# A change to a kernel

A Trainium2 kernel in Tile. Each change is traced through the code before it is run; then its result is given, and at the end why.

## The inputs

From the reference program:

~~~python
D_MODEL = 1024
BATCH = 1
SEQ = 256
DEPTH = 2
GRID_W = 64
CTX_LEN = 256
EPS = 1e-6
ROPE_THETA = 10000.0
Q_BLOCK = 128
FOURIER_WIDTH = D_MODEL // 4
FOURIER_GROUPS = 4
FOURIER_GROUP_DIM = FOURIER_WIDTH // FOURIER_GROUPS
DIFF_WIDTH = D_MODEL - FOURIER_WIDTH
DIFF_HEAD_DIM = 64
DIFF_V_DIM = 2 * DIFF_HEAD_DIM
DIFF_HEADS = DIFF_WIDTH // DIFF_V_DIM
IN_WIDTH_EVEN = 3 * DIFF_WIDTH + FOURIER_WIDTH
ATTN_SCALE = DIFF_HEAD_DIM ** -0.5
LAMBDA_STD = 0.1
CONV_WIDTH = 31
D_FF = -(-8 * D_MODEL // (3 * 256)) * 256
N_A_LAYERS = DEPTH // 2
N_B_LAYERS = DEPTH - N_A_LAYERS
D_RNN = D_MODEL
RG_HEADS = 4
RG_BLOCK = D_RNN // RG_HEADS
CONV_W = 4
RG_C = 8.0
HEAD_DIM = 128
N_HEADS = D_MODEL // HEAD_DIM
D_ATT = N_HEADS * HEAD_DIM
MOBA_BLOCK = 256
MOBA_TOPK = 3
Q_CHUNK = 16
NEG_INF = -1e30
_drawn_inputs = setup_inputs
def setup_inputs(seed=0):
    out = dict(first_inputs(seed))
    for name, value in second_inputs(seed + 1).items():
        if name != "x":
            out[name + "_2"] = value
    return out
def setup_inputs(seed=0):
    import zlib
    import numpy as np
    out = dict(_drawn_inputs(seed))
    spreads = {}
    factors = {'ev_lambda_q2': 8.0,
     'od_pw1_b': 8.0,
     'od_dw_b': 6.042,
     'od_ln_g': 3.55,
     'od_ln_b': 7.726,
     'od_pw2_b': 5.187,
     'norm_g_2': 5.685,
     'rg_conv_b_2': 7.574,
     'rg_b_a_2': 8.0,
     'rg_b_x_2': 8.0,
     'kv_norm_g_2': 8.0,
     'kv_mod_b_2': 8.0,
     'final_norm_g_2': 2.795}
    for name, (base, spread) in spreads.items():
        noise = np.random.default_rng([zlib.crc32(name.encode()), seed]).standard_normal(out[name].shape)
        drawn = base * np.exp(spread * noise) if base else spread * noise
        out[name] = jnp.asarray(drawn.astype(out[name].dtype))
    for name, factor in factors.items():
        out[name] = (out[name] * factor).astype(out[name].dtype)
    return out
~~~

## The kernel

This version passes the check below. Parts that the changes do not touch are left out, as marked.

~~~python
import math
from contextlib import ExitStack, contextmanager
import numpy as np
import concourse.bacc as bacc
import concourse.bass as bass
import concourse.tile as tile
from concourse import mybir
from concourse.bass_utils import run_bass_kernel_spmd
F32 = mybir.dt.float32
F32R = mybir.dt.float32r
AF = mybir.ActivationFunctionType
OP = mybir.AluOpType
AX = mybir.AxisListType
D = 1024
KT = 8
S = 256
FF = 2816
NF = FF // 256
EPS = 1e-6
HD = 6
TAPS = 31
HALO = TAPS // 2
# ... lines 23 to 37 left out
def _constants():
# ... lines 39 to 60 left out
    sc = np.zeros((128, 128), np.float32)
# ... lines 62 to 72 left out
    cb = np.concatenate([perm, cos, sin, ct, st, cc, sc, one_col], axis=1)
# ... lines 74 to 76 left out
NCB = 1984
# ... lines 78 to 84 left out
class Weights:
    RAW = 3
    def __init__(self, rawp, hlp, load, split):
        self.rawp, self.load_, self.split_ = rawp, load, split
        self.slots = [("h", hlp)] * 5
        self.chunks, self.raws, self.halves, self.held = [], {}, {}, []
        self.loaded = self.done = self.used = 0
    def add(self, kind, src):
        self.chunks.append((kind, src))
    def load(self, n=1):
        while n and self.loaded < min(len(self.chunks), self.done // 2 + self.RAW):
            raw = self.rawp.tile([128, 2048], F32, name="raw", tag="raw")
# ... lines 97 to 100 left out
    def ahead(self, n=9):
        while n and self.slots and self.done < 2 * self.loaded:
            c, j = divmod(self.done, 2)
            kind = self.chunks[c][0]
            raw = self.raws[c]
# ... lines 106 to 111 left out
            hi, lo = [slot[1].tile([128, a, 1024 // a], F32R, name=slot[0] + t, tag=slot[0] + t) for t in ("hi", "lo")]
# ... lines 113 to 119 left out
    def get(self, n=1):
        self.slots += self.held
        self.load(self.RAW)
        self.ahead()
        out = [self.halves.pop(self.used + i) for i in range(n)]
        self.held = [x[2] for x in out]
        self.used += n
        return [x[:2] for x in out]
def body(ctx, tc, A):
    nc = tc.nc
    V, ACT, G, SP, PE = nc.vector, nc.scalar, nc.gpsimd, nc.sync, nc.tensor
    ET = mybir.EngineType
    ctx.enter_context(tc.manual_schedule(engines={ET.PE, ET.SP}))
    consts = ctx.enter_context(tc.tile_pool(name="consts", bufs=1))
    rawp = ctx.enter_context(tc.tile_pool(name="rawp", bufs=3))
    hlp = ctx.enter_context(tc.tile_pool(name="hlp", bufs=5))
    mvp = ctx.enter_context(tc.tile_pool(name="mvp", bufs=3))
    wk = ctx.enter_context(tc.tile_pool(name="wk", bufs=2))
    psm = ctx.enter_context(tc.tile_pool(name="psm", bufs=3, space=bass.MemoryType.PSUM))
    psa = ctx.enter_context(tc.tile_pool(name="psa", bufs=4, space=bass.MemoryType.PSUM))
    psv = ctx.enter_context(tc.tile_pool(name="psv", bufs=1, space=bass.MemoryType.PSUM))
# ... lines 141 to 144 left out
    xT = consts.tile([128, KT, S], F32, name="xT")
# ... lines 146 to 149 left out
    def cview(name):
        o, n = COLS[name]
        return cols[:, o:o + n]
# ... lines 153 to 157 left out
    eps = consts.tile([128, 1], F32, name="eps")
# ... lines 159 to 161 left out
    def mm_tile():
        return psm.tile([128, 512], F32, name="mm", tag="mm")
    def acc_tile():
        return psa.tile([128, 512], F32, name="acc", tag="acc")
    def tmp(name="t", w=256, pool=None, bufs=2):
        return (pool or wk).tile([128, w], F32, name=name, tag=f"{name}{w}", bufs=bufs)
    sc = consts.tile([128, 24], F32, name="sc")
# ... lines 169 to 174 left out
    class mv:
# ... lines 176 to 178 left out
        tiles = {}
        acc = None
# ... lines 181 to 229 left out
    def mod(name):
        if SEG[name] not in mv.ready:
            flush()
        assert SEG[name] in mv.ready, name
        return mods[:, SEG[name]]
    def pump(n):
        for _ in range(n):
            w, s, q = mv_next("pe")
            if q == 0:
                flush()
                mv.ps = psv.tile([128, 256], F32, name="mvps", tag="mvps")
            o = 0 if s < 12 else 16
            for kk in range(2):
                k = 2 * q + kk
                st = st0[:, k] if s < 2 else sc[:, o + k:o + k + 1].to_broadcast([128, 32])
                for g in range(4):
                    PE.matmul(mv.ps[32 * g:32 * g + 32], st, w[:, kk, 256 * g:256 * g + 256],
                              start=(k == 0), stop=(k == KT - 1), skip_group_check=True, tile_position=(0, 32 * g))
            mv_done()
            if q == 3:
                ps = mv.ps
                mv.todo.append(lambda: mv_finish(s, ps))
    def dve_tick(n):
        for _ in range(n):
            if mv.used >= len(mv.chunks) or mv.chunks[mv.used][0] != "dve":
                return
            w, s, q = mv_next("dve")
            kk, half = divmod(mv.op, 2)
            k = 2 * q + kk
            o = 0 if s < 12 else 16
            c = sc[:, o + k:o + k + 1]
            cs = slice(512 * half, 512 * half + 512)
            if k == 0 and half == 0:
                flush()
                mv.acc = mv.accp()
            with later():
                if k == 0:
                    V.tensor_scalar(mv.acc[:, cs], w[:, kk, cs], c, None, op0=OP.mult)
                else:
                    V.scalar_tensor_tensor(out=mv.acc[:, cs], in0=w[:, kk, cs], scalar=c, in1=mv.acc[:, cs],
                                           op0=OP.mult, op1=OP.add)
            mv.op = (mv.op + 1) % 4
            if mv.op == 0:
                mv_done()
                if q == 3:
                    def sums(acc=mv.acc, s=s):
                        ps = psv.tile([128, 256], F32, name="mvps", tag="mvps")
                        for g in range(4):
                            PE.matmul(ps[32 * g:32 * g + 32], ones[:, 0:32], acc[:, 256 * g:256 * g + 256],
                                      start=True, stop=True, skip_group_check=True, tile_position=(0, 32 * g))
                        mv_finish(s, ps)
                    mv.todo += [lambda: None] * mv.lag + [sums]
    crit = []
    @contextmanager
    def later():
        with ExitStack() as st:
            for i in crit:
                st.enter_context(tc.issue_after(i))
            yield
    def gain(name, scale, g):
        t = consts.tile([128, KT], F32, name=name)
        V.scalar_tensor_tensor(out=t, in0=scale, scalar=1.0, in1=g, op0=OP.add, op1=OP.mult)
        return t
# ... lines 293 to 299 left out
    W = Weights(rawp, hlp, load, split)
# ... lines 301 to 306 left out
    def add_ffn(l):
        for f in range(NF + 1):
            if f < NF:
                W.add("cols", A[f"w13_{l}"][2 * f])
                W.add("cols", A[f"w13_{l}"][2 * f + 1])
            if f:
                W.add("down", A[f"w2_{l}"][f - 1])
    add_ffn(0)
    for name, n in (("pw1", 8), ("pw2", 4)):
        for c in range(n):
            W.add("cols", A[name][c])
    add_ffn(1)
    for c in range(4):
        W.add("cols", A["rg_w_in"][c])
    W.add("cols", A["rg_w_a"])
    W.add("cols", A["rg_w_x"])
    for c in range(4):
        W.add("cols", A["rg_w_in"][4 + c])
    for c in range(4):
        W.add("cols", A["rg_w_out"][c])
    for c in range(4):
        W.add("cols", A["w_k"][c])
    for c in range(4):
        W.add("cols", A["att_w_in"][c])
    for c in range(4):
        W.add("rows", A["w_v"][c])
        W.add("cols", A["att_w_in"][4 + c])
    for c in range(4):
# ... lines 335 to 341 stand in the diff
        PE.matmul(ps, hi[:, k], rl, start=False, stop=False, skip_group_check=True)
        PE.matmul(ps, lo[:, k], rh, start=False, stop=last, skip_group_check=True)
    def mm3(pss, whls, xhl, ks=range(KT), xs=None, bank=1, before=None):
        n = len(ks)
        for i, k in enumerate(ks):
            if before:
                before(k)
            for b, (ps, whl) in enumerate(zip(pss, whls)):
                mm3k(ps, whl, xhl, k, k, i == 0 and b % bank == 0, i == n - 1, xs)
    def hilo(hi, lo, t, bias=None):
        if bias is None:
            a = ACT.activation(hi, t, AF.Copy)
            b = V.tensor_tensor(out=lo, in0=t, in1=hi, op=OP.subtract)
        else:
# ... lines 356 to 363 stand in the diff
            crit.clear()
            pss = [(acc_tile() if n + i < (4 if before else 3) else mm_tile())[:, 0:256] for i in range(m)]
            mm3(pss, ws, hl, ks, before=before if n == 0 else None)
            for i in range(m):
                evac(n + i, pss[i])
                if hook:
                    hook(n + i)
            tick()
            n += m
    class Sums:
        def __init__(self, n=1, dve=0, weights=None, to=None):
            self.ps = mm_tile()
            self.n, self.pend, self.count, self.at, self.dve, self.acc = n, [], 0, 0, dve, None
            self.w, self.to = weights, to
        def add(self, *ts):
            if self.count < self.dve:
                if self.acc is None:
                    self.acc = ts
                else:
                    to = self.acc if self.to is None else self.to
                    for o, a, t in zip(to, self.acc, ts):
                        V.tensor_tensor(out=o, in0=a, in1=t, op=OP.add)
                    self.acc = to
                if self.count == self.dve - 1:
                    self.pend.append(self.acc)
            else:
                self.pend.append(ts)
            self.count += 1
        def square(self, x):
            sq = tmp("sa", bufs=2) if self.count == 0 and self.dve else tmp("sq", bufs=4)
            ACT.activation(sq, x, AF.Square)
            self.add(sq)
        def pe(self):
            last = KT - max(self.dve - 1, 0) - 1
            for ts in self.pend:
                for i, t in enumerate(ts):
                    for j in range(2):
                        o = self.ps[:, 2 * i + j:2 * i + j + 1] if self.w is None else self.ps[:, j:j + 3:2]
                        r = onesd[:, 0:1] if self.w is None else self.w[:, self.at]
                        PE.matmul(o, t[:, 128 * j:128 * j + 128], r,
# ... lines 404 to 415 stand in the diff
        return wk.tile([128, n], F32, name="sm", tag=f"sm{n}", bufs=4)
# ... lines 417 to 465 stand in the diff
                first = f == 0 and j == 0
                fin = last and j == 1
                gh, gl = ghl[0][:, j], ghl[1][:, j]
                PE.matmul(o, hi[:, n], gh, start=(first and n % 2 == 0), stop=False, skip_group_check=True)
                PE.matmul(o, hi[:, n], gl, start=False, stop=False, skip_group_check=True)
                PE.matmul(o, lo[:, n], gh, start=False, stop=fin, skip_group_check=True)
                if last and i % 4 == 3:
                    sums.pe()
# ... lines 474 to 479 stand in the diff
            gl = fp.tile([128, 2, 256], F32R, name="gl", tag="gl", bufs=2)
            def evac(j, ps):
                s = tmp("fs")
                ACT.activation(s, ps[:, 0:256], AF.Silu)
                g = tmp("fg")
# ... lines 485 to 496 stand in the diff
                crit.clear()
            else:
                for j in range(2):
                    ws = W.get(2)
                    ps = mm_tile()
                    mm3([ps[:, 0:256]], ws[0:1], hl)
                    mm3([ps[:, 256:512]], ws[1:2], hl)
                    evac(j, ps)
                    tick()
                    hook()
            if f == NF - 1:
                preload(AF.Sqrt)
            if prev is not None:
                down(*prev)
# ... lines 511 to 528 stand in the diff
            G.dma_start(fw[r:r + 64, g // 2, r:r + 64], A["fw"][g])
        G.memset(qz, 0.0)
        cT = vsb.rearrange("p a b -> p (a b)")[:, 0:2048].rearrange("p (k s) -> p k s", k=KT)
        xr = ksb[:, 2:6].rearrange("p a b -> p (a b)").rearrange("p (k s) -> p k s", k=KT)
        SP.dma_start(cT, A["cT"])
        mv_load()
        sx, sx2 = Sums(1, KT), Sums(1, KT)
        for k in range(KT):
            sx.square(xT[:, k])
        rx = rstd(sx)
        for k in range(KT):
            sx2.square(cT[:, k])
        pump(1)
        rc = rstd(sx2, 1)
        pump(1)
        with ExitStack() as p0:
            cxp = p0.enter_context(tc.tile_pool(name="cxp", bufs=1))
            hh = cxp.tile([128, KT, 512], F32R, name="h0hi")
            hl_ = cxp.tile([128, KT, 512], F32R, name="h0lo")
            pump(1)
            flush()
            gx = gain("gx", mod("a0.sc1"), cview("mix_g0"))
            gc = gain("gc", modc[:, 1], cview("mix_g0"))
            for k in range(KT):
                V.scalar_tensor_tensor(out=cT[:, k], in0=cT[:, k], scalar=gc[:, k:k + 1], in1=rc,
                                       op0=OP.mult, op1=OP.mult)
                V.scalar_tensor_tensor(out=xr[:, k], in0=xT[:, k], scalar=gx[:, k:k + 1], in1=rx,
# ... lines 556 to 564 left out
            lam = l0.tile([128, 1], F32, name="lam")
            V.scalar_tensor_tensor(out=lam, in0=le[:, 0:1], scalar=0.2, in1=le[:, 1:2], op0=OP.add, op1=OP.subtract)
# ... lines 567 to 573 left out
            lmb = cview("rg_lambda")
            ACT.activation(e, lmb, AF.Abs)
            ACT.activation(e, e, AF.Exp, scale=-1.0)
            V.tensor_scalar(z, e, 2.0, None, op0=OP.add)
            V.reciprocal(z, z)
# ... lines 579 to 584 left out
            V.tensor_tensor(out=pz, in0=pz, in1=z, op=OP.mult)
            V.tensor_scalar(sp4, lmb, -4.0, 0.0, op0=OP.mult, op1=OP.max)
            V.scalar_tensor_tensor(out=sp4, in0=pz, scalar=8.0, in1=sp4, op0=OP.mult, op1=OP.add)
            V.tensor_scalar(nsp4, sp4, -1.0, None, op0=OP.mult)
            V.tensor_scalar(sp2, sp4, 0.5, None, op0=OP.mult)
            hb = consts.tile([128, 2, 8], F32, name="hb")
# ... lines 591 to 597 stand in the diff
            for k in range(KT):
                if k == 1:
                    W.ahead(2)
                hilo(hh[:, k, 0:256], hl_[:, k, 0:256], cT[:, k], modc[:, 0, k:k + 1])
                crit[:] = hilo(hh[:, k, 256:512], hl_[:, k, 256:512], xr[:, k], shx[:, k:k + 1])
            vacc = cxp.tile([128, 1024], F32, name="vacc")
            mv.accp = lambda: vacc
            def rope(src, outs):
                pr = mm_tile()[:, 0:256]
                PE.matmul(pr, cbv("perm"), src, start=True, stop=True)
                t1 = tmp("rp1", pool=cxp)
                V.tensor_tensor(out=t1, in0=src, in1=cbv("cos"), op=OP.mult)
                t2 = tmp("rp2", pool=cxp, bufs=1)
# ... lines 611 to 617 left out
            pk = [mm_tile(), mm_tile()]
            mm3(pk, W.get(2), (hh, hl_))
            crit.clear()
            for h in range(HD):
# ... lines 622 to 633 left out
            for h in range(HD):
                ps = mm_tile()[:, 0:256]
                mm3([ps], W.get(1), (hh, hl_), xs=slice(256, 512))
                ropes()
                kr = tmp("kr", pool=cxp)
                ACT.activation(kr, ps, AF.Copy)
                pend.append((kr, [(0, 64, qz[0:64, h, 0]), (64, 128, qz[64:128, h, 1])]))
                tick()
                dve_tick(2)
            def rows(ws, tb, hh, hl_):
                ps = mm_tile()[:, 0:256]
                ts = slice(128 * tb, 128 * tb + 128)
                for k in range(KT):
                    hi, lo = ws[k // 4]
                    PE.matmul(ps, hh[:, k, ts], hi[:, k % 4], start=(k == 0), stop=False)
                    PE.matmul(ps, hh[:, k, ts], lo[:, k % 4], start=False, stop=False)
                    PE.matmul(ps, hl_[:, k, ts], hi[:, k % 4], start=False, stop=(k == KT - 1))
                return ps
            for c in range(4):
                ws = W.get(2)
                for tb in (range(4) if c < 3 else range(2, 4)):
                    ps = rows(ws, tb, hh, hl_)
                    ropes()
                    if c < 3:
                        ACT.activation(vsb[:, tb, 256 * c:256 * c + 256], ps, AF.Copy)
                    else:
                        ACT.activation(fsb[:, tb - 2], ps, AF.Copy)
                    tick()
                    dve_tick(2)
# ... lines 663 to 670 stand in the diff
            pss = psv.tile([128, 256], F32, name="mvps", tag="mvps")[0:32]
            sg = at.tile([128, 1], F32, name="sg", tag="sg", bufs=1)
            V.tensor_scalar(sg, col("subln_g"), 0.8, None, op0=OP.mult)
            half = {}
            aTs = {}
            def scores(i):
# ... lines 677 to 679 left out
                for c in range(2):
                    sp_ = acc_tile()
                    PE.matmul(sp_, qz[:, h, c, 128 * qb:128 * qb + 128], ksb[:, h], start=True, stop=True)
                    V.tensor_reduce(out=s[:, c:c + 1], in_=sp_, axis=AX.X, op=OP.max)
                    V.tensor_scalar(s[:, 2 + c:3 + c], s[:, c:c + 1], -0.125, None, op0=OP.mult)
                    ACT.activation(p[:, c], sp_, AF.Exp, bias=s[:, 2 + c:3 + c], scale=0.125,
                                   accum_out=s[:, 4 + c:5 + c])
                half[i] = (p, s)
            def combine(i):
                p, s = half[i]
                V.reciprocal(s[:, 6:8], s[:, 4:6])
                V.tensor_scalar(s[:, 7:8], s[:, 7:8], lam, None, op0=OP.mult)
                V.tensor_scalar(p[:, 1], p[:, 1], s[:, 7:8], None, op0=OP.mult)
                V.scalar_tensor_tensor(out=p[:, 0], in0=p[:, 0], scalar=s[:, 6:7], in1=p[:, 1],
                                       op0=OP.mult, op1=OP.subtract)
            def turn(i):
                h, qb = divmod(i, 2)
                p, _ = half.pop(i)
# ... lines 698 to 731 left out
            def channels(cbk):
# ... lines 733 to 736 left out
                ACT.activation(zs, pz, AF.Copy)
                pzs.append(zs)
            def groups(cbk):
                pf = mm_tile()[:, 0:256]
                PE.matmul(pf, fw[:, cbk], pzs[cbk], start=True, stop=True)
                t = tmp("fg")
                ACT.activation(t, pf, AF.Copy)
                hilo(oh[:, HD + cbk], ol[:, HD + cbk], t)
            def subln(h):
                pb = mm_tile()[:, 0:256]
                PE.matmul(pb, ident[0:32, h:h + 1].to_broadcast([32, 128]), rr[0:32], start=True, stop=True)
                t = tmp("ht")
                V.scalar_tensor_tensor(out=t, in0=osb[:, h], scalar=sg, in1=pb, op0=OP.mult, op1=OP.mult)
                hilo(oh[:, h], ol[:, h], t)
            NH = 2 * HD
            for i in range(NH + 2):
# ... lines 753 to 758 left out
                if i >= 2:
                    turn(i - 2)
                if i >= 4 and i % 2 == 0:
                    values((i - 4) // 2)
                if i >= 5 and i % 2 == 1:
# ... lines 764 to 769 stand in the diff
            channels(1)
            groups(0)
            groups(1)
            rt = at.tile([128, 256], F32, name="rt", tag="rt", bufs=1)
# ... lines 774 to 808 stand in the diff
        PADW = 288
        XW = S + 28
        up = cv.tile([128, 3, PADW], F32, name="up")
        G.memset(up, 0.0)
        vv = cv.tile([128, KT, S], F32, name="vv")
# ... lines 814 to 824 stand in the diff
            x4s[n] = x4
        def taps(n):
            w4 = cv.tile([128, 4, 8, 32], F32, name="w4", tag="w4", bufs=2)
            with later():
                V.tensor_tensor(out=w4, in0=quad[:, None, None, :].to_broadcast([128, 4, 8, 32]),
                                in1=dww[:, n, :, :, None].to_broadcast([128, 4, 8, 32]), op=OP.mult)
# ... lines 831 to 834 left out
        sums = Sums(2, KT - 1, to=(macc, sq0))
        def center(n):
            V.tensor_tensor(out=vv[:, n], in0=vv[:, n], in1=s4, op=OP.subtract)
            sq = tmp("sq", bufs=4)
            ACT.activation(sq, vv[:, n], AF.Square)
            sums.add(vv[:, n], sq)
        def conv(n):
            x4, w4 = x4s.pop(n), w4s.pop(n)
            pc = acc_tile()[:, 0:256]
            for r in range(8):
                for g in range(4):
                    PE.matmul(pc[32 * g:32 * g + 32], w4[:, g, r], x4[:, g, 4 * r:4 * r + S],
                              start=(r == 0), stop=(r == 7), skip_group_check=True, tile_position=(0, 32 * g))
            ACT.activation(vv[:, n], pc, AF.Identity, bias=col("dw_b", n))
            if n == 1:
                V.tensor_tensor(out=macc, in0=vv[:, 0], in1=vv[:, 1], op=OP.add)
            elif n in (2, 3):
                V.tensor_tensor(out=macc, in0=macc, in1=vv[:, n], op=OP.add)
            elif n > 3:
                center(n)
        def shift():
# ... lines 856 to 866 stand in the diff
        for n in range(2, KT):
            ws = W.get(2)
            p = mm_tile()
            mm3([p[:, 0:256]], ws[0:1], hl)
            mm3([p[:, 256:512]], ws[1:2], hl)
            glu(n, p[:, 0:256], p[:, 256:512])
            taps(n - 1)
            tick()
            dve_tick(3)
# ... lines 876 to 881 left out
        gate = mod("a1.g1")
        gb = cv.tile([128, KT], F32, name="gb")
        V.tensor_tensor(out=gb, in0=gate, in1=cview("pw2_b"), op=OP.mult)
# ... lines 885 to 887 left out
        sums.pe()
        preload(AF.Sqrt)
        conv(KT - 1)
        pump(1)
        sums.pe()
        pump(1)
        mu = sums.ps[:, 0:2]
        rn = small(4)
        var = small()
        m2 = small()
        V.tensor_copy(m2, mu)
        V.tensor_tensor(out=var, in0=m2, in1=m2, op=OP.mult)
        V.tensor_tensor(out=var, in0=sums.ps[:, 2:4], in1=var, op=OP.subtract)
        ACT.activation(var, var, AF.Sqrt, bias=eps)
        V.reciprocal(rn[:, 0:2], var)
# ... lines 903 to 909 stand in the diff
            V.tensor_tensor(out=t, in0=t, in1=rnb[:, 256:512], op=OP.add)
            t2 = tmp("fs")
            ACT.activation(t2, t, AF.Silu, bias=col("ln_b", n), scale=col("ln_g", n))
            hilo(sh[:, n], sl[:, n], t2)
# ... lines 914 to 920 stand in the diff
        fg2 = consts.tile([128, KT, 2], F32, name="fg2")
# ... lines 922 to 967 stand in the diff
        crit[:] = last
        def gates(n):
            hd, j = divmod(n, 2)
            ps = mm_tile()
            mm3([ps[:, 0:256]], [wax[j]], (uh, ul), (2 * hd, 2 * hd + 1))
            mm3([ps[:, 256:512]], [wax[2 + j]], (uh, ul), (2 * hd, 2 * hd + 1))
            th = tmp("fs")
            ACT.activation(th, ps[:, 0:256], AF.Tanh, bias=hb[:, 0, n:n + 1], scale=0.5)
            th2 = tmp("fg")
            ACT.activation(th2, ps[:, 256:512], AF.Tanh, bias=hb[:, 1, n:n + 1], scale=0.5)
            V.tensor_scalar(av[:, n], th, 1.0, sp4[:, n:n + 1], op0=OP.add, op1=OP.mult)
            V.scalar_tensor_tensor(out=bv[:, n], in0=th2, scalar=1.0, in1=cu[:, n], op0=OP.add, op1=OP.mult)
        def decay(n0, n1):
            for t, f, c in ((a2, AF.Exp, -2.0), (tv, AF.Tanh, 1.0), (av, AF.Exp, -1.0)):
                ACT.activation(t[:, n0:n1], av[:, n0:n1], f, scale=c)
# ... lines 983 to 986 left out
            gates(n)
            if n in (3, 5, 7):
                decay({3: 0, 5: 4, 7: 6}[n], n + 1)
        for n in range(KT):
            with later():
# ... lines 992 to 998 stand in the diff
            V.tensor_tensor_scan(hs, av[:, n], bv[:, n], 0.0, OP.mult, OP.add)
            sg = tmp("fg")
            ACT.activation(sg, ps, AF.Silu)
# ... lines 1002 to 1025 stand in the diff
        sm = 128.0 ** -0.5
        probs, pTs, sgs = {}, {}, {}
        def scores2(h):
            s = ab.tile([128, 8], F32, name="s2", tag="s2", bufs=6)
            ps = []
            for qb in range(2):
                w = 128 * (qb + 1)
                sp_ = acc_tile()[:, 0:w]
                PE.matmul(sp_, qq[:, h, 128 * qb:128 * qb + 128], kk[:, h, 0:w], start=True, stop=True)
# ... lines 1035 to 1040 left out
                ACT.activation(p, p, AF.Exp, bias=s[:, 4 * qb + 1:4 * qb + 2], scale=sm,
# ... lines 1042 to 1044 left out
        def norm2(h):
            ps, s = probs[h]
            for qb in range(2):
                V.reciprocal(s[:, 4 * qb + 3:4 * qb + 4], s[:, 4 * qb + 2:4 * qb + 3])
                V.tensor_scalar(ps[qb], ps[qb], s[:, 4 * qb + 3:4 * qb + 4], None, op0=OP.mult)
        def turn2(h):
# ... lines 1051 to 1057 left out
            ACT.activation(pT[:, 0], pt[:, 0:256], AF.Copy)
            ACT.activation(pT[:, 1, 128:256], pt[:, 384:512], AF.Copy)
            pTs[h] = pT
        def values2(h):
            pT = pTs.pop(h)
            po = mm_tile()[:, 0:256]
# ... lines 1064 to 1066 left out
            t = tmp("ht")
            V.tensor_tensor(out=t, in0=sgs.pop(h), in1=po, op=OP.mult)
            hilo(oh[:, h], ol[:, h], t)
        def gate2(h):
            ps = mm_tile()[:, 0:256]
            mm3([ps], W.get(1), ha)
            sg = tmp("fg")
            ACT.activation(sg, ps, AF.Silu)
            sgs[h] = sg
        scores2(0)
        scores2(1)
        norm2(0)
# ... lines 1079 to 1085 stand in the diff
            gate2(2 * c)
            if c < 3:
                scores2(2 * c + 2)
            turn2(2 * c + 1)
            values2(2 * c)
            if c < 3:
# ... lines 1092 to 1097 left out
        sums = residual_project((oh, ol), mod("m1.g"))
        rb = rstd(sums)
        for k in range(KT):
            V.scalar_tensor_tensor(out=xT[:, k], in0=xT[:, k], scalar=col("final_norm_g_2", k), in1=rb,
                                   op0=OP.mult, op1=OP.mult)
            if k in (3, 5, 7):
                k0 = {3: 0, 5: 4, 7: 6}[k]
                SP.dma_start(A["out"][k0:k + 1].rearrange("k p s -> p k s"), xT[:, k0:k + 1])
# ... lines 1106 to 1161 left out
def kernel(**inputs):
    arrays = _layout_inputs(inputs)
    nc = bacc.Bacc("TRN2", target_bir_lowering=False, num_devices=1)
    A = {k: nc.dram_tensor(f"{k}_d", v.shape, mybir.dt.from_np(v.dtype), kind="ExternalInput").ap()
         for k, v in arrays.items()}
    A["out"] = nc.dram_tensor("out_d", (KT, 128, S), F32, kind="ExternalOutput").ap()
# ... lines 1168 to 1172 left out
~~~

## The check

Each version is built for the chip and then run in the instruction-level simulator with its race detector on. The run must end, and the outputs must be finite and agree with the reference within bounds. A version can fail by a data race, a semaphore race, a deadlock, NaN or inf, wrong values, a read of memory that it has not written, or a refusal by the build. The simulator fills memory that was never written with NaN and refuses most reads of bytes that still belong to an earlier tile. Tile gives a tile its slot at its first write; tiles of one tag take their slots in the order in which the code first writes them, while other ready work may be reordered; a deadlock over slots is found when the kernel is built.

## Change 1, to the kernel above

~~~diff
--- before.py
+++ after.py
@@ -335,7 +335,7 @@
         W.add("cols", A["att_w_out"][c])
     def mm3k(ps, whl, xhl, k, kx, first, last, xs=None):
         hi, lo = whl
-        xh, xl = xhl
+        xh, xl = xhl[:2]
         rh = xh[:, kx] if xs is None else xh[:, kx, xs]
         rl = xl[:, kx] if xs is None else xl[:, kx, xs]
         PE.matmul(ps, hi[:, k], rh, start=first, stop=False, skip_group_check=True)
@@ -356,8 +356,7 @@
             a = ACT.activation(hi, t, AF.Identity, bias=bias)
             b = V.scalar_tensor_tensor(out=lo, in0=t, scalar=bias, in1=hi, op0=OP.add, op1=OP.subtract)
         return [a.ins, b.ins]
-    def project(nblocks, hl, evac, first=2, hook=None, ks=range(KT), before=None):
-        n = 0
+    def project(nblocks, hl, evac, first=2, hook=None, ks=range(KT), before=None, n=0):
         while n < nblocks:
             m = first if n == 0 else 1
             ws = W.get(m)
@@ -404,12 +403,12 @@
                                   start=(self.at == 0 and i + j == 0), stop=(self.at == last), skip_group_check=True)
                 self.at += 1
             self.pend = []
-    def spread(v):
+    def spread(v, room=acc_tile):
         n = v.shape[1]
         dg = wk.tile([128, 4, 128], F32, name="dg", tag="dg", bufs=1)[:, 0:n]
         for j in range(n):
             V.tensor_scalar(dg[:, j], ident, v[:, j:j + 1], None, op0=OP.mult)
-        ps = acc_tile()[:, 0:128 * n]
+        ps = room()[:, 0:128 * n]
         PE.matmul(ps, ones, dg.rearrange("p a b -> p (a b)"), start=True, stop=True)
         return ps
     def small(n=2):
@@ -417,49 +416,96 @@
     dum = consts.tile([128, 1], F32, name="dum")
     def preload(func):
         ACT.activation(dum, eps, func)
+    def inverse(sums):
+        r = small()
+        ACT.activation(r, sums.ps[:, 0:2], AF.Sqrt, bias=eps)
+        V.reciprocal(r, r)
+        return r
     def rstd(sums, fillers=0):
         sums.pe()
         pump(fillers)
-        r = small()
-        ACT.activation(r, sums.ps[:, 0:2], AF.Sqrt, bias=eps)
-        V.reciprocal(r, r)
-        return spread(r)
-    def htile(pool, bufs=2):
-        hh = pool.tile([128, KT, S], F32R, name="hhi", tag="hhi", bufs=bufs)
-        hl = pool.tile([128, KT, S], F32R, name="hlo", tag="hlo", bufs=bufs)
-        return hh, hl
+        return spread(inverse(sums))
+    hn = []
+    def htile():
+        pool = hn[0]
+        hn.reverse()
+        hh = pool.tile([128, KT, S + 2], F32R, name="hhi", tag="hhi")
+        hl = pool.tile([128, KT, S + 2], F32R, name="hlo", tag="hlo")
+        return hh[:, :, 0:S], hl[:, :, 0:S], hh, hl
     def modulated(x, rb, gn, sh, hl, ks=range(KT)):
-        hi, lo = hl
+        hi, lo = hl[:2]
         for k in ks:
             t = tmp("ht")
             V.scalar_tensor_tensor(out=t, in0=x[:, k], scalar=gn[:, k:k + 1], in1=rb, op0=OP.mult, op1=OP.mult)
             last = hilo(hi[:, k], lo[:, k], t, bias=sh[:, k:k + 1])
         return last
+    class Raw:
+        def __init__(self, g, sh, hl=None):
+            self.g, self.sh = g, sh
+            self.hl = hl or htile()[2:]
+            hi, lo = self.hl
+            v = sh[:, :, None].to_broadcast([128, KT, 2])
+            ACT.activation(hi[:, :, S:], v, AF.Copy)
+            V.tensor_tensor(out=lo[:, :, S:], in0=v, in1=hi[:, :, S:], op=OP.subtract)
+        def add(self, n):
+            hi, lo = self.hl
+            g = self.g[:, n:n + 1]
+            ACT.activation(hi[:, n, 0:S], xT[:, n], AF.Identity, scale=g)
+            V.scalar_tensor_tensor(out=lo[:, n, 0:S], in0=xT[:, n], scalar=g, in1=hi[:, n, 0:S],
+                                   op0=OP.mult, op1=OP.subtract)
+        def products(self, sums, chain=inverse):
+            ws = W.get(4)
+            crit.clear()
+            pss = [acc_tile()[:, 0:S + 2] for _ in range(4)]
+            def before(k):
+                if k == 2:
+                    sums.pe()
+                    self.r = chain(sums)
+                if k == 4:
+                    self.rb = spread(self.r, mm_tile)
+            mm3(pss, ws, self.hl, before=before)
+            return pss
+        def normed(self):
+            h = htile()
+            crit[:] = modulated(xT, self.rb, self.g, self.sh, h)
+            self.rs = tmp("sa", bufs=2)
+            with later():
+                ACT.activation(self.rs, self.rb, AF.Copy)
+            return h
+        def settle(self, ps):
+            t, b = tmp("sq", bufs=4), small(1)
+            V.tensor_copy(b, ps[:, S:S + 1])
+            V.tensor_tensor(out=t, in0=ps[:, 0:S], in1=self.rs, op=OP.mult)
+            return t, b
     def residual(ps, n, gate):
         V.scalar_tensor_tensor(out=xT[:, n], in0=ps, scalar=gate[:, n:n + 1], in1=xT[:, n],
                                op0=OP.mult, op1=OP.add)
-    def residual_project(hl, gate, first=4, hook=None, ks=range(KT), before=None):
+    def residual_project(hl, gate, raw=None, ks=range(KT), before=None):
         sums = Sums(1, KT)
         def evac(n, ps):
             residual(ps, n, gate)
             sums.square(xT[:, n])
-            if hook:
-                hook(n)
+            if raw:
+                raw.add(n)
         preload(AF.Sqrt)
-        project(KT, hl, evac, first, None, ks, before)
+        project(KT, hl, evac, 4, None, ks, before)
         return sums
-    def ffn(fp, hl, gate, cols2, hook, late):
-        acc = [acc_tile().rearrange("p (a b) -> p a b", a=2) for _ in range(4)]
-        sums = None
+    def ffn(fp, raw, pss, gate, cols2, hook, following):
+        hl = raw.normed()
+        acc = []
+        sums = nxt = None
         def down(f, ghl):
-            nonlocal sums
+            nonlocal sums, nxt
             w2 = W.get(2)
             last = f == NF - 1
             order = [(j, n) for j in range(2) for n in range(KT)]
             if last:
                 g = mod(gate)
+                nxt = following()
                 sums = Sums(1, 6) if cols2 is None else Sums(1, 0, cols2)
                 order = [(j, n) for m in range(4) for n in (2 * m, 2 * m + 1) for j in range(2)]
+            if not acc:
+                acc.extend(acc_tile().rearrange("p (a b) -> p a b", a=2) for _ in range(4))
             for i, (j, n) in enumerate(order):
                 hi, lo = w2[j]
                 o = acc[n // 2][:, n % 2]
@@ -474,6 +520,7 @@
                     for n in (i // 2 - 1, i // 2):
                         residual(acc[n // 2][:, n % 2], n, g)
                         sums.square(xT[:, n])
+                        nxt.add(n)
         prev = None
         for f in range(NF):
             gh = fp.tile([128, 2, 256], F32R, name="gh", tag="gh", bufs=2)
@@ -485,12 +532,15 @@
                 V.tensor_tensor(out=g, in0=s, in1=ps[:, 256:512], op=OP.mult)
                 hilo(gh[:, j], gl[:, j], g)
             if f == 0:
-                ws = W.get(4)
-                ps = [mm_tile(), mm_tile()]
-                mm3([ps[0][:, 0:256], ps[0][:, 256:512], ps[1][:, 0:256], ps[1][:, 256:512]], ws, hl, bank=2)
-                evac(0, ps[0])
-                evac(1, ps[1])
-                pump(late)
+                for j in range(2):
+                    t, b = raw.settle(pss[2 * j])
+                    s = tmp("fs")
+                    ACT.activation(s, t, AF.Silu, bias=b)
+                    t, b = raw.settle(pss[2 * j + 1])
+                    g = tmp("fg")
+                    V.scalar_tensor_tensor(out=g, in0=t, scalar=b, in1=s, op0=OP.add, op1=OP.mult)
+                    hilo(gh[:, j], gl[:, j], g)
+                pump(4)
                 tick()
                 hook()
                 hook()
@@ -511,18 +561,18 @@
                 hook()
             prev = (f, (gh, gl))
         down(*prev)
-        return sums
+        return nxt, sums
     with ExitStack() as p1:
         l0 = p1.enter_context(tc.tile_pool(name="l0", bufs=1))
-        cb = l0.tile([128, NCB], F32, name="cb")
+        ksb = l0.tile([128, HD * 512], F32, name="ksb", tag="ksb").rearrange("p (a b) -> p a b", a=HD)
+        qz = l0.tile([128, HD * 512], F32, name="qz", tag="qz").rearrange("p (a c b) -> p a c b", a=HD, c=2)
+        fsb = l0.tile([128, 2, 256], F32, name="fsb")
+        fw = l0.tile([128, 2, 128], F32, name="fw")
+        vsb = l0.tile([128, 3072], F32, name="vsb", tag="vsb").rearrange("p (a b) -> p a b", a=4)
+        cb = l0.tile([128, KT * (S + 2)], F32, name="cb", tag="cb")
         def cbv(name):
             o, n = CB_OFF[name]
             return cb[:, o:o + n]
-        ksb = l0.tile([128, HD, 512], F32, name="ksb")
-        qz = l0.tile([128, HD, 2, 256], F32, name="qz")
-        vsb = l0.tile([128, 4, 768], F32, name="vsb")
-        fsb = l0.tile([128, 2, 256], F32, name="fsb")
-        fw = l0.tile([128, 2, 128], F32, name="fw")
         G.memset(fw, 0.0)
         for g in range(4):
             r = 64 * (g % 2)
@@ -591,7 +641,7 @@
             V.tensor_scalar(hb[:, 0], cview("rg_b_a"), 0.5, None, op0=OP.mult)
             V.tensor_scalar(hb[:, 1], cview("rg_b_x"), 0.5, None, op0=OP.mult)
             W.load(1)
-            SP.dma_start(cb, A["cb"])
+            SP.dma_start(cb[:, 0:NCB], A["cb"])
             pump(2)
             flush()
             shx = mod("a0.sh1")
@@ -663,8 +713,6 @@
             while mv.chunks[mv.used][0] == "dve":
                 dve_tick(1)
             flush()
-        att = p1.enter_context(tc.tile_pool(name="att", bufs=2))
-        oh, ol = htile(att, 1)
         with ExitStack() as p2:
             at = p2.enter_context(tc.tile_pool(name="at", bufs=2))
             osb = at.tile([128, HD, 256], F32, name="osb", tag="osb", bufs=1)
@@ -764,6 +812,9 @@
                     squares((i - 5) // 2)
             values(HD - 1)
             preload(AF.Sqrt)
+            oh = l0.tile([128, HD * 512], F32R, name="oh", tag="ksb")[:, 0:KT * S]
+            ol = l0.tile([128, HD * 512], F32R, name="ol", tag="qz")[:, 0:KT * S]
+            oh, ol = [t.rearrange("p (k s) -> p k s", s=S) for t in (oh, ol)]
             times(1)
             channels(0)
             squares(HD - 1)
@@ -774,35 +825,26 @@
             ACT.activation(rt[0:32], pss, AF.Sqrt, bias=eps[0:32], scale=1.0 / 128)
             rr = at.tile([128, 256], F32, name="rr", tag="rr", bufs=1)
             V.reciprocal(rr[0:32], rt[0:32])
-            sums = residual_project((oh, ol), mod("a0.g1"), 4, None, (6, 7, 0, 1, 2, 3, 4, 5),
+            rh = l0.tile([128, 3072], F32R, name="rh", tag="vsb")[:, 0:KT * (S + 2)]
+            rl = l0.tile([128, KT * (S + 2)], F32R, name="rl", tag="cb")
+            raw = Raw(gain("gf0", mod("a0.sc2"), cview("ffn_g0")), mod("a0.sh2"),
+                      [t.rearrange("p (k s) -> p k s", k=KT) for t in (rh, rl)])
+            sums = residual_project((oh, ol), mod("a0.g1"), raw, (6, 7, 0, 1, 2, 3, 4, 5),
                                     lambda k: subln((k + 2) % KT) if k not in (4, 5) else None)
-    hn = ctx.enter_context(tc.tile_pool(name="hn", bufs=2))
+            pss = raw.products(sums)
+    hn += [ctx.enter_context(tc.tile_pool(name=f"hn{i}", bufs=1)) for i in range(2)]
     mvx = ctx.enter_context(tc.tile_pool(name="mvx", bufs=1))
     mv.free.append(("mvx", mvx))
     W.slots.append(("x", mvx))
     mv_load()
-    def ffn_layer(fp, l, sums, sh, scale, gate, name, cols2, hook):
-        g = gain(name, mod(scale), cview(f"ffn_g{l}"))
-        sh = mod(sh)
-        pump(1)
-        rb = rstd(sums, 1)
-        hl = htile(hn)
-        pump(1 if l == 0 else 2)
-        crit[:] = modulated(xT, rb, g, sh, hl)
-        return ffn(fp, hl, gate, cols2, hook, 1 if l == 0 else 0)
     with tc.tile_pool(name="f0", bufs=1) as fp:
         mv.accp = lambda: fp.tile([128, 1024], F32, name="vacc", tag="vacc")
-        sums = ffn_layer(fp, 0, sums, "a0.sh2", "a0.sc2", "a0.g2", "gf0", None, lambda: dve_tick(2))
+        raw, sums = ffn(fp, raw, pss, "a0.g2", None, lambda: dve_tick(2),
+                        lambda: Raw(gain("g1", mod("a1.sc1"), cview("mix_g1")), mod("a1.sh1")))
         while mv.chunks[mv.used][0] == "dve":
             dve_tick(1)
-    g1 = gain("g1", mod("a1.sc1"), cview("mix_g1"))
-    sh1 = mod("a1.sh1")
-    pump(1)
-    rb = rstd(sums, 1)
-    hl = htile(hn)
-    pump(1)
-    pump(1)
-    crit[:] = modulated(xT, rb, g1, sh1, hl)
+    pss = raw.products(sums)
+    hl = raw.normed()
     with ExitStack() as p3:
         cv = p3.enter_context(tc.tile_pool(name="cv", bufs=1))
         mv.accp = lambda: cv.tile([128, 1024], F32, name="vacc", tag="vacc")
@@ -814,11 +856,13 @@
         pw1b = cview("pw1_b")
         dww = cview("dw_w").rearrange("p (n g r) -> p n g r", n=KT, g=4)
         x4s, w4s = {}, {}
-        def glu(n, pa, pg):
+        def glu(n, pa, pg, ba=None, bg=None):
+            ba = pw1b[:, n:n + 1] if ba is None else ba
+            bg = pw1b[:, 8 + n:9 + n] if bg is None else bg
             sg = tmp("fs")
-            ACT.activation(sg, pg, AF.Sigmoid, bias=pw1b[:, 8 + n:9 + n])
-            V.scalar_tensor_tensor(out=up[:, n % 3, HALO:HALO + S], in0=pa, scalar=pw1b[:, n:n + 1],
-                                   in1=sg, op0=OP.add, op1=OP.mult)
+            ACT.activation(sg, pg, AF.Sigmoid, bias=bg)
+            V.scalar_tensor_tensor(out=up[:, n % 3, HALO:HALO + S], in0=pa, scalar=ba, in1=sg,
+                                   op0=OP.add, op1=OP.mult)
             x4 = cv.tile([128, 4, XW], F32, name="x4", tag="x4", bufs=3)
             for t in range(4):
                 SP.dma_start(x4[32 * t:32 * t + 32], up[:, n % 3, t:t + XW])
@@ -856,11 +900,12 @@
             pm = mm_tile()[:, 0:256]
             PE.matmul(pm, onesd, macc, start=True, stop=True)
             ACT.activation(s4, pm, AF.Copy, scale=2.0)
-        ws = W.get(4)
-        ps = [mm_tile(), mm_tile()]
-        mm3([ps[0][:, 0:256], ps[0][:, 256:512], ps[1][:, 0:256], ps[1][:, 256:512]], ws, hl, bank=2)
-        glu(0, ps[0][:, 0:256], ps[0][:, 256:512])
-        glu(1, ps[1][:, 0:256], ps[1][:, 256:512])
+        for n in range(2):
+            (ta, ba), (tg, bg) = [raw.settle(p) for p in pss[2 * n:2 * n + 2]]
+            V.tensor_tensor(out=ba, in0=ba, in1=pw1b[:, n:n + 1], op=OP.add)
+            V.tensor_tensor(out=bg, in0=bg, in1=pw1b[:, 8 + n:9 + n], op=OP.add)
+            glu(n, ta, tg, ba, bg)
+        pump(4)
         taps(0)
         tick()
         crit.clear()
@@ -903,7 +948,7 @@
         V.scalar_tensor_tensor(out=rn[:, 2:4], in0=m2, scalar=-1.0, in1=rn[:, 0:2], op0=OP.mult, op1=OP.mult)
         rnb = spread(rn)
         pump(1)
-        sh, sl = htile(hn)
+        sh, sl, _, _ = htile()
         for n in range(KT):
             t = tmp("ht")
             V.tensor_tensor(out=t, in0=vv[:, n], in1=rnb[:, 0:256], op=OP.mult)
@@ -914,7 +959,8 @@
         pump(1)
         for n in range(KT):
             V.tensor_scalar(xT[:, n], xT[:, n], gb[:, n:n + 1], None, op0=OP.add)
-        sums = residual_project((sh, sl), gate)
+        raw = Raw(gain("gf1", mod("a1.sc2"), cview("ffn_g1")), mod("a1.sh2"))
+        sums = residual_project((sh, sl), gate, raw)
     with tc.tile_pool(name="f1", bufs=1) as fp:
         mv.accp = lambda: fp.tile([128, 1024], F32, name="vacc", tag="vacc")
         fg = cview("final_g")
@@ -922,46 +968,53 @@
         V.memset(fg2, 1.0 / D)
         V.tensor_tensor(out=fg2[:, :, 1], in0=fg2[:, :, 1], in1=fg, op=OP.mult)
         V.tensor_tensor(out=fg2[:, :, 1], in0=fg2[:, :, 1], in1=fg, op=OP.mult)
-        sums = ffn_layer(fp, 1, sums, "a1.sh2", "a1.sc2", "a1.g2", "gf1", fg2, lambda: dve_tick(2))
+        def following():
+            g2 = gain("g2", mod("m0.sc"), cview("norm_g20"))
+            V.tensor_tensor(out=g2, in0=g2, in1=fg, op=OP.mult)
+            return Raw(g2, mod("m0.sh"))
+        pss = raw.products(sums)
+        raw, sums = ffn(fp, raw, pss, "a1.g2", fg2, lambda: dve_tick(2), following)
         while mv.chunks[mv.used][0] == "dve":
             dve_tick(1)
-    g2 = gain("g2", mod("m0.sc"), cview("norm_g20"))
-    V.tensor_tensor(out=g2, in0=g2, in1=fg, op=OP.mult)
-    sh2 = mod("m0.sh")
-    pump(1)
-    sums.pe()
-    r1c, rbc = small(), small()
-    V.tensor_scalar(rbc, sums.ps[:, 0:2], EPS, EPS * EPS, op0=OP.mult, op1=OP.add)
-    V.tensor_tensor(out=rbc, in0=rbc, in1=sums.ps[:, 2:4], op=OP.add)
-    ACT.activation(rbc, rbc, AF.Sqrt)
-    V.reciprocal(rbc, rbc)
-    pump(1)
-    rb = spread(rbc)
-    pump(1)
+    r1c = small()
+    def chain(sums):
+        r = small()
+        V.tensor_scalar(r, sums.ps[:, 0:2], EPS, EPS * EPS, op0=OP.mult, op1=OP.add)
+        V.tensor_tensor(out=r, in0=r, in1=sums.ps[:, 2:4], op=OP.add)
+        ACT.activation(r, r, AF.Sqrt)
+        V.reciprocal(r, r)
+        ACT.activation(r1c, sums.ps[:, 0:2], AF.Sqrt, bias=eps)
+        V.reciprocal(r1c, r1c)
+        return r
+    pss = raw.products(sums, chain)
+    hl = raw.normed()
     with ExitStack() as p4:
         rg = p4.enter_context(tc.tile_pool(name="rg", bufs=1))
-        hl = htile(hn)
-        crit[:] = modulated(xT, rb, g2, sh2, hl)
-        pump(1)
-        ACT.activation(r1c, sums.ps[:, 0:2], AF.Sqrt, bias=eps)
-        V.reciprocal(r1c, r1c)
         ub = rg.tile([128, KT, S + 3], F32, name="ub")
         G.memset(ub[:, :, 0:3], 0.0)
         cu = rg.tile([128, KT, S], F32, name="cu")
         av = rg.tile([128, KT, S], F32, name="av")
         a2 = rg.tile([128, KT, S], F32, name="a2")
         tv = ub.rearrange("p k s -> p (k s)")[:, 0:KT * S].rearrange("p (k s) -> p k s", k=KT)
-        uh, ul = htile(hn)
+        uh, ul, _, _ = htile()
         cw = cview("rg_conv_w").rearrange("p (k t) -> p k t", k=KT)
         last = []
         def evac_u(n, ps):
-            ACT.activation(ub[:, n, 3:3 + S], ps, AF.Copy)
+            if n < 4:
+                t, b = raw.settle(ps)
+                ACT.activation(ub[:, n, 3:3 + S], t, AF.Identity, bias=b)
+                ps = ub[:, n, 3:3 + S]
+            else:
+                ACT.activation(ub[:, n, 3:3 + S], ps, AF.Copy)
             ACT.activation(cu[:, n], ps, AF.Identity, scale=cw[:, n, 3:4], bias=col("rg_conv_b", n))
             for t in range(3):
                 V.scalar_tensor_tensor(out=cu[:, n], in0=ub[:, n, t:t + S], scalar=cw[:, n, t:t + 1],
                                        in1=cu[:, n], op0=OP.mult, op1=OP.add)
             last[:] = hilo(uh[:, n], ul[:, n], cu[:, n])
-        project(KT, hl, evac_u, 4)
+        for n in range(4):
+            evac_u(n, pss[n])
+        pump(4)
+        project(KT, hl, evac_u, 1, n=4)
         r1 = spread(r1c)
         wax = W.get(4)
         bv = cu
@@ -992,7 +1045,8 @@
                 V.scalar_tensor_tensor(out=xT[:, n], in0=xT[:, n], scalar=fg[:, n:n + 1], in1=r1,
                                        op0=OP.mult, op1=OP.mult)
         ACT.activation(tv, tv, AF.Sqrt, scale=0.25)
-        yh, yl = htile(hn)
+        hn.reverse()
+        yh, yl, _, _ = htile()
         def evac_g(n, ps):
             V.tensor_tensor(out=bv[:, n], in0=tv[:, n], in1=bv[:, n], op=OP.mult)
             hs = tmp("fs")
@@ -1002,24 +1056,24 @@
             V.tensor_tensor(out=hs, in0=hs, in1=sg, op=OP.mult)
             hilo(yh[:, n], yl[:, n], hs)
         project(KT, hl, evac_g, first=1)
-        sums = residual_project((yh, yl), mod("m0.g"))
-    gk = gain("gk", mod("kv.sc"), cview("kv_norm_g"))
+        raw = Raw(gain("gk", mod("kv.sc"), cview("kv_norm_g")), mod("kv.sh"))
+        sums = residual_project((yh, yl), mod("m0.g"), raw)
     ga = gain("ga", mod("m1.sc"), cview("norm_g21"))
-    shk, sha = mod("kv.sh"), mod("m1.sh")
-    pump(1)
-    rb = rstd(sums, 1)
-    pump(1)
+    sha = mod("m1.sh")
+    pss = raw.products(sums)
+    hk = raw.normed()
     with ExitStack() as p5:
         ab = p5.enter_context(tc.tile_pool(name="ab", bufs=2))
-        hk = htile(hn)
-        ha = htile(hn)
-        crit[:] = modulated(xT, rb, gk, shk, hk)
-        pump(1)
+        ha = htile()
+        pump(4)
         assert mv.used == len(mv.chunks)
         kk, vb, qq = [mvp.tile([128, 2, 1024], F32, name="mvp", tag="mvp") for _ in range(3)]
         kk, qq = [t.rearrange("p a (k s) -> p (a k) s", s=S) for t in (kk, qq)]
-        project(KT, hk, lambda n, ps: ACT.activation(kk[:, n], ps, AF.Copy), 4,
-                lambda n: modulated(xT, rb, ga, sha, ha, [n]))
+        for n in range(4):
+            t, b = raw.settle(pss[n])
+            ACT.activation(kk[:, n], t, AF.Identity, bias=b)
+        modulated(xT, raw.rs, ga, sha, ha)
+        project(KT, hk, lambda n, ps: ACT.activation(kk[:, n], ps, AF.Copy), 1, n=4)
         project(KT, ha, lambda n, ps: ACT.activation(qq[:, n], ps, AF.Copy), 1)
         oh = ab.tile([128, KT, S], F32R, name="oh", bufs=1)
         ol = ab.tile([128, KT, S], F32R, name="ol", bufs=1)
@@ -1079,7 +1133,7 @@
         for c in range(4):
             ws = W.get(2)
             for tb in range(2):
-                ps = rows(ws, tb, *hk)
+                ps = rows(ws, tb, *hk[:2])
                 ACT.activation(vb[:, tb, 256 * c:256 * c + 256], ps, AF.Copy)
             norm2(2 * c + 1)
             turn2(2 * c)
~~~

### Trace

1. Hunks in order.
- `mm3k` slices `xhl[:2]`, and `project` gains `n=0`.
- `spread` gains `room`, and `inverse` is split from `rstd`.
- `htile` alternates two bufs=1 pools, 258 columns wide.
- `Raw` is new: `add`, `products`, `normed`, `settle` (tags sa256, sq256, sm1).
- `residual_project` and `ffn` take `raw`; ffn's acc tiles are created at the first `down`; `following` runs in the last `down`.
- l0: ksb, qz, vsb, cb get tags that oh, ol, rh, rl reuse; pool att goes.
- ffn0, conv, ffn1, rg and kv now start from `raw.products(sums)`, then `raw.normed()`, with the fillers gathered into `pump(4)`.

2. Arithmetic. `add` writes hi+lo of g·x, and `__init__` writes hi+lo of sh into columns 256 and 257. A product tile therefore holds Wᵀ(g·x) in 0:256 and Wᵀsh in column 256. `settle` gives `t = ps*rs` and `b = ps[:, S:S+1]`; rs copies rb, which `spread` makes constant down partitions with r[s] along the row. So t+b = Wᵀ(g·x·r+sh), which is what `modulated` produced. Silu(t+b0)·(t'+b1) matches evac. In conv b gains `pw1b` column n for the value and 8+n for the gate. evac_u adds b before the taps and scales the settled ub by `cw[:, n, 3:4]`. The formulas agree.

3. Weight order. `W.get(4)` returns halves 0 to 3 of two chunks, the same four as the removed `W.get(4)` lines. ffn uses pss[2j] as gate and pss[2j+1] as up, as ws 0..3 did. `project(..., 1, n=4)` has m = 1 and takes the other four. Slots: the first products runs inside p1 with five "h" slots, before the "x" slot is appended. The last `get(1)` holds one; `self.slots += self.held` returns it, so four halves fit.

4. PSUM. Each pss is 258·4 = 1032 bytes of one 2 KiB bank, with bank=1, so every tile starts its own bank at k=0. The Trainium skill's PSUM page says `first_mm` clears the whole bank; sums.ps and rb sit in other tiles, hence other banks. acc holds four, all taken by pss. Would `spread` need a fifth? `spread(self.r, mm_tile)` takes mm: sums.ps plus rb, two of three. ffn's four acc tiles appear at f=1, after the settles at f=0 have read pss. No slot cycle.

5. Sums. For Sums(1,8) the accumulator is pended at count 7, `last` = 0, and one pe at k=2 closes it. For Sums(1,6), pend holds the accumulator, n=6 and n=7, `last` = 2; the final `down` calls pe before the squares of n=6,7, and those remain for products. With cols2, `last` = 7 and the remainder also falls to products. `chain` then reads a finished tile.

6. Pools hn, starting [0,1].
- ffn0 normed takes 0; following takes 1; conv normed takes 0 (ffn0's products are finished in PE order).
- sh,sl take 1 after the raw products; Raw gf1 takes 0 after the pw1 matmuls.
- ffn1 normed takes 1; following 0; rg normed 1; uh,ul 0.
- The order is now [1,0]; `hn.reverse()` makes it [0,1], so yh,yl take 0 after gates, while hl in pool 1 is still read by evac_g.
- Raw gk takes 1 after that project; hk takes 0 after residual_project has read yh; ha takes 1 after products.
Without the explicit reverse, yh would have landed on the live hl; the line `hn.reverse()` before it prevents that.

7. Unwritten columns. Does a matmul read 256:258 of a tile nobody filled? Only `mm3(pss, ws, self.hl, ...)` uses full width, and `__init__` fills both halves' `[:, :, S:]`. normed tiles are used through `[:, :, 0:S]`.

8. l0 reuse. oh and ol follow ksb and qz, whose last printed reader is `scores`, before the tail. rh follows vsb, read by values, the last being `values(HD - 1)`. rl follows cb; channels, squares and times all precede the Raw line, and `subln` reads ident, sg, rr and osb. Bodies at 698 to 731 are left out, but all their printed calls come earlier. vsb also carried cT, finished long before. `W` and `mv` do not touch these tags. rh and rl are read only inside p1, by `Raw` itself and last by products; normed after p1 reads xT and rb. cb is loaded through `cb[:, 0:NCB]`, 1984 of 2064 columns, and read by the offsets within 1984.

9. Rebinding. `pss` in p2 named the psv tile for squares; it is rebound after `squares(HD - 1)` and after the Sqrt into rt. `oh` is bound before `groups(0)`.

10. Pump counts. Old ffn0: 1+1+1+late 1 = 4; conv 1+1+1+1; ffn1 1+1+2; rg 1+1+1+1; the end 1+1+1+1. Each is now `pump(4)`. Is the closure `lambda: mv_finish(s, ps)` unsafe when one call loops over four chunks? s would change only if q==3 fell before the fourth trip. The removed groups of four also took one whole segment each, so q runs 0..3 and s stays one value.

11. Readiness. `following` calls mod("a1.sc1") and mod("a1.sh1") before the drain loop. By then the hooks number 2 + 10·2 + 10 = 32, each `dve_tick(2)`, 64 operations at 16 per segment: four whole segments, and `mod` flushes the lagged sums. Three are needed: a0.g2 for `mod(gate)` and these two. The segment list is left out; in order of need, the three come first. m0.sc and m0.sh are served by the `pump(4)` of ffn1 and the `dve_tick(3)` calls of conv. The other moved mods (a0.sc2, a1.sc2, kv.sc and their shifts) were formerly taken before any further pump, so only project ticks lie between.

12. Work tiles. sa256 has two slots: a Sums accumulator and rs; the next sa comes after rs's readers. `modulated(xT, raw.rs, ga, sha, ha)` precedes the next Sums. sq256 has four slots and settle keeps at most two. sm1 has four. r1c shares sm2 with r, two of four, until `spread(r1c)`.

13. Engine order and legality. rs is issued behind the last modulated ACT instruction; that one needs rb, ht slots and a free hn slot, none needing rs. SP's x4 copies wait for glu, which waits for products and not for the later `pump(4)`. Each VectorE instruction has one PSUM tensor (ps with rs in SBUF; rb with xT), which the Trainium skill's PSUM page requires. hi tails are written as F32R by ACT and lo tails by VectorE, as hilo does.

14. xT order. rg scales xT by fg·r1 after normed has read xT; Raw gk adds after the new residual. Final norm keeps `rstd(sums)`.

15. Space. hn grows by 256 bytes, l0 by 320 for cb, sm1 by little, and att's 16 KiB goes. No total can be formed.

16. No fault stands. The riskiest access is the early `mod` in `following`, closed by 64 operations against 48 as far as the printed lines show; next is the pool alternation, closed by `hn.reverse()`. The forecast is a pass, with a builder assertion or space refusal as the remaining risk.

Verdict before the run: it passes the check (chance of passing: 85 in 100).

### Result

The version passed the check.

## Why change 1 passed

A near version deadlocked:

~~~text
DeadlockException: Deadlock detected!
Tile hhi_9026 (needed by I-9079, InstActivation from kernel.py::353) is waiting for a slot of tag 'hhi' (without tag= or offset=, a tile's tag is its name) of pool 'hn1' (bufs=1); all of that tag's slots are held by hhi_8531.
Tile fs_9150 (needed by I-9151, InstTensorScalarPtr from kernel.py::1052) is waiting for a slot of tag 'fs256' of pool 'wk' (bufs=2); all of that tag's slots are held by fs_9074, fs_9111.
Tile fg_9228 (needed by I-9229, InstActivation from kernel.py::1054) is waiting for a slot of tag 'fg256' of pool 'wk' (bufs=2); all of that tag's slots are held by fg_9152, fg_9189.
[cut]
~~~

From that version to this one:

~~~diff
--- before.py
+++ after.py
@@ -1046,4 +1046,5 @@
                                        op0=OP.mult, op1=OP.mult)
         ACT.activation(tv, tv, AF.Sqrt, scale=0.25)
+        hn.reverse()
         yh, yl, _, _ = htile()
         def evac_g(n, ps):
~~~

Easiest to break was the two-pool alternation in `htile`, with one slot per tag. Followed from `[hn0, hn1]`: ffn0 takes 0, its successor 1, conv 0, `sh` 1, `gf1` 0, ffn1 1, the next `Raw` 0, `hl` of the rg part 1, `uh` 0. The strict turn would then give `yh` pool 1. But `hl` stays live: `project(KT, hl, evac_g, first=1)` reads it in all eight blocks, while `evac_g` writes `yh` from the first block on. `uh` is finished, since the gates precede. `hn.reverse()` before `yh, yl, _, _ = htile()` sends `yh` to pool 0; the `gk` `Raw` then takes 1 after `hl`, `hk` 0, `ha` 1.

The near version lacks only that line. Its message names `hhi_9026` waiting for `hn1`, held by `hhi_8531`: by the alternation, `yh` and `hl`. The two `fs256` and two `fg256` slots fill behind it, so the evacuations stop. Likely the PE then runs out of free PSUM tiles before its last read of `hl`; that part of the message is cut.

The deciding rule, from the message and the code: a tile whose tag has one slot cannot be first written until the last reader of the slot's holder has run, and here that reader stands later in the code, behind evacuations that the write holds up.

On a chip. No chip run of this version is shown, and a pass in the simulator leaves that open.

The trace in hindsight. One detail of step 6 is wrong: `evac_g` does not read `hl`; the matmuls of `project(KT, hl, evac_g, first=1)` do. The conclusion stands. Step 6 decided it: recounting the turns gives `hl` in pool 1, `uh` in 0, and `yh` in 0 only through `hn.reverse()`, and the near version's deadlock confirms its claim about that line.

Step 16 puts the early `mod` first and this alternation second; the near run bears on the second. Steps 8, 10 and 11 rested partly on left-out lines: the bodies reading `cb` and `vsb`, the chunk order behind "q runs 0..3", and the segment list and `flush`. The pass settles these, and the unformed space total of step 15, for the build and simulator only.

To carry over. When tiles alternate between two single-slot pools, write down the pool of every allocation and the last reader of each holder. For a tile still to be read after the next tile on its pool is first written, such as an input read again after an intermediate, flipping the order before that allocation is one cure, as here.
